# A change to a kernel

A Trainium2 kernel in Tile. Each change is traced through the code before it is run; then its result is given, and at the end why.

## The inputs

From the reference program:

~~~python
D_MODEL = 1024
BATCH = 1
SEQ = 1024
DEPTH = 1
GRID_W = 64
NA_HEAD_DIM = 64
NA_WIDTH = D_MODEL // 2
NA_HEADS = NA_WIDTH // NA_HEAD_DIM
NA_KH = 8
NA_KW = 16
GLA_HEADS = 4
GLA_VAL_WIDTH = D_MODEL - NA_WIDTH
GLA_DV = GLA_VAL_WIDTH // GLA_HEADS
GLA_DK = GLA_DV // 2
GLA_KEY_WIDTH = GLA_HEADS * GLA_DK
GLA_GATE_RANK = 16
GLA_GATE_NORM = 16.0
GLA_CHUNK = 64
D_MIX = NA_WIDTH + GLA_VAL_WIDTH
D_FF = 4 * D_MODEL
IN_SPLITS = [NA_WIDTH, NA_WIDTH, NA_WIDTH,
             GLA_KEY_WIDTH, GLA_KEY_WIDTH, GLA_VAL_WIDTH, GLA_VAL_WIDTH,
             GLA_GATE_RANK, GLA_GATE_RANK]
D_IN = sum(IN_SPLITS)
EPS = 1e-6
kernel_name = "hybrid_natten_gla_encoder_block"
_drawn_inputs = setup_inputs
def setup_inputs(seed: int = 0) -> dict:
    key = jax.random.key(seed)
    ks = jax.random.split(key, 16)
    nrm = lambda k, shape, s: jax.random.normal(k, shape, jnp.float32) * s
    L = DEPTH
    return {
        "x": nrm(ks[0], (BATCH, SEQ, D_MODEL), 1.0),
        "ln_mix_g": 1.0 + nrm(ks[1], (L, D_MODEL), 0.02),
        "w_in": nrm(ks[2], (L, D_MODEL, D_IN), D_MODEL ** -0.5),
        "na_rpb": nrm(ks[3], (L, NA_HEADS, 2 * NA_KH - 1, 2 * NA_KW - 1), 0.02),
        "gla_gate_up_fwd": nrm(ks[4], (L, GLA_GATE_RANK, GLA_KEY_WIDTH), GLA_GATE_RANK ** -0.5),
        "gla_gate_bias_fwd": nrm(ks[5], (L, GLA_KEY_WIDTH), 0.1),
        "gla_gate_up_bwd": nrm(ks[6], (L, GLA_GATE_RANK, GLA_KEY_WIDTH), GLA_GATE_RANK ** -0.5),
        "gla_gate_bias_bwd": nrm(ks[7], (L, GLA_KEY_WIDTH), 0.1),
        "gla_norm_g": 1.0 + nrm(ks[8], (L, GLA_DV), 0.02),
        "w_out": nrm(ks[9], (L, D_MIX, D_MODEL), D_MIX ** -0.5),
        "ln_ff_g": 1.0 + nrm(ks[10], (L, D_MODEL), 0.02),
        "w_ff1": nrm(ks[11], (L, D_MODEL, D_FF), D_MODEL ** -0.5),
        "w_ff2": nrm(ks[12], (L, D_FF, D_MODEL), D_FF ** -0.5),
        "ln_final_g": 1.0 + nrm(ks[13], (D_MODEL,), 0.02),
    }
def setup_inputs(seed=0):
    import zlib
    import numpy as np
    out = dict(_drawn_inputs(seed))
    spreads = {}
    factors = {'ln_mix_g': 2.951,
     'na_rpb': 41.136,
     'gla_gate_bias_fwd': 4.035,
     'gla_gate_bias_bwd': 4.263,
     'gla_norm_g': 6.445,
     'ln_ff_g': 10.278,
     'ln_final_g': 7.498}
    for name, (base, spread) in spreads.items():
        noise = np.random.default_rng([zlib.crc32(name.encode()), seed]).standard_normal(out[name].shape)
        drawn = base * np.exp(spread * noise) if base else spread * noise
        out[name] = __import__('jax').numpy.asarray(drawn.astype(out[name].dtype))
    for name, factor in factors.items():
        out[name] = (out[name] * factor).astype(out[name].dtype)
    return out
~~~

## The kernel

This version passes the check below. Parts that the changes do not touch are left out, as marked.

~~~python
from contextlib import ExitStack
import numpy as np
import concourse.bass as bass
import concourse.tile as tile
from concourse import mybir
from concourse._compat import with_exitstack
from concourse.masks import make_identity
F32 = mybir.dt.float32
F32R = mybir.dt.float32r
U32 = mybir.dt.uint32
AF = mybir.ActivationFunctionType
ALU = mybir.AluOpType
PSUM = bass.MemoryType.PSUM
DRAM = bass.MemoryType.DRAM
P = 128
D = 1024
T = 1024
H = 512
NK = D // P
ROWS, COLS = 16, 64
NB = 8
CW = 8
NH = 8
GH = 4
CH = 64
NCH = T // CH
FF = 4096
FCH = 4
EPS = 1e-6
LNSH = 2.0 ** -44
NEG = -1.0e36
GLA_PRE = 11
GLA_MID = 7
GLA_LATE = 8
GLA_FILL = (
# ... lines 36 to 40 left out
FILL_ORDER = (('v', 0), ('r', 0), ('v', 1), ('q', 1), ('r', 1), ('v', 2), ('v', 3), ('r', 3), ('r', 2), ('n', 0))
SOON = 200
SOON_W = 100
SOON_O = 100
SOON_V = 50
NA_PRE = 8
NA_LATE = 4
NA_NEXT = 1
NA_FILL = (
# ... lines 50 to 54 left out
WARM = 8
@with_exitstack
def block_kernel(ctx, tc, xT, g_mix, w_in, w_z, rpb, na_mask, gu, gb, g_gla, sel_f, sel_b,
                 rst, w_out, g_ff, w1, w2, g_fin, out):
    nc = tc.nc
    V, S, DMA, G = nc.vector, nc.scalar, nc.sync, nc.gpsimd
    L = "left"
    R = "right"
    pool = lambda name, side, bufs=1: tc.tile_pool(name=name, bufs=bufs, side=side)
    ps = ctx.enter_context(tc.tile_pool(name="ps", bufs=2, space=PSUM))
    dr = ctx.enter_context(tc.tile_pool(name="dr", bufs=1, space=DRAM))
    cst = ctx.enter_context(pool("cst", L))
    ctx.enter_context(pool("padl", L)).tile([P, 16], F32, tag="padl", name="padl")
    stg = ctx.enter_context(pool("stg", L, 2))
    ctx.enter_context(pool("padr", R)).tile([P, 24], F32, tag="padr", name="padr")
    def bank(tag, name):
        return ps.tile([P, H], F32, tag=tag, name=name)
    ident = cst.tile([P, P], F32, tag="ident", name="ident")
    make_identity(nc, ident)
    ones = cst.tile([P, P], F32, tag="ones", name="ones")
    V.memset(ones, 1.0)
    gmix = cst.tile([P, NK], F32, tag="gmix", name="gmix")
    gff = cst.tile([P, NK], F32, tag="gff", name="gff")
    gfin = cst.tile([P, NK], F32, tag="gfin", name="gfin")
    ggla = cst.tile([P, 1], F32, tag="ggla", name="ggla")
    gbs = cst.tile([P, GH], F32, tag="gbs", name="gbs")
# ... lines 81 to 83 left out
    small = cst.tile([P, 8], F32, tag="small", name="small")
# ... lines 85 to 91 left out
        def matmul(self, *args, **kw):
            tc.keep_in_program_order(nc.tensor.matmul(*args, **kw))
        def transpose(self, *args, **kw):
            tc.keep_in_program_order(nc.tensor.transpose(*args, **kw))
    PE = Ordered()
    class Fill:
        def __init__(self):
            self.gens, self.lates = [], []
        def add(self, gen, name=None):
            self.gens.append((gen, name))
        def later(self, steps, do, name):
            self.lates.append([steps, do, name])
        def step(self):
            try:
                next(self.gens[0][0])
            except StopIteration:
                self.gens.pop(0)
                return 0
            for t in self.lates:
                t[0] -= 1
            while self.lates and self.lates[0][0] <= 0:
                self.lates.pop(0)[1]()
            return 1
        def run(self, steps=1 << 30):
            while steps > 0 and self.gens:
                steps -= self.step()
        def at(self, table, *place):
            for i in place:
                table = table[i]
            self.run(table)
        def until(self, name):
            while any(n == name for _, n in self.gens):
                self.step()
            while any(t[2] == name for t in self.lates):
                self.lates.pop(0)[1]()
    def weights(block, eng=None):
        with tc.high_priority(offset=SOON_W):
            wf = stg.tile([P, D], F32, tag="wf", name="wf")
            DMA.dma_start(wf, block)
            return split(wf, eng)
    def split(wf, eng=None, steps=1):
        wh = stg.tile([P, D], F32R, tag="wh", name="wh")
        wl = stg.tile([P, D], F32R, tag="wl", name="wl")
        for i in range(steps):
            c = slice(i * D // steps, (i + 1) * D // steps)
            S.copy(wh[:, c], wf[:, c])
            (eng or V).tensor_tensor(wl[:, c], wf[:, c], wh[:, c].bitcast(F32), op=ALU.subtract)
        return wh, wl
    def product(dst, w, xh, xl, ks=range(NK), woff=0, first=True, last=True):
        wh, wl = w
        for k in ks:
            a = wh[:, woff + k * P: woff + (k + 1) * P]
            b = wl[:, woff + k * P: woff + (k + 1) * P]
            h, l = xh(k), xl(k)
            PE.matmul(dst, a, h, start=first and k == ks[0], stop=False)
            PE.matmul(dst, a, l, start=False, stop=False)
            PE.matmul(dst, b, h, start=False, stop=last and k == ks[-1])
            yield
    def run(gen):
        for _ in gen:
            pass
    def rstd_from(v, scale, wk, tag, n, tmp=None, bufs=1, y=None, split=False):
        if y is None:
            y = wk.tile([P, n], F32, tag=tag + "y", name=tag + "y")
        t = wk.tile([P, n], F32, tag=tmp or tag + "t", name=tag + "t", bufs=bufs)
        S.activation(t, v, AF.Ln, bias=epsb, scale=scale * LNSH)
        S.activation(y, t, AF.Exp, bias=expb, scale=-0.5)
        u = wk.tile([P, n], F32, tag=tmp or tag + "u", name=tag + "u", bufs=bufs)
        if split:
            V.tensor_scalar(u, v, -0.5 * scale, -0.5 * EPS, op0=ALU.mult, op1=ALU.add)
        else:
            S.activation(u, v, AF.Identity, bias=epsn, scale=-0.5 * scale)
        S.activation(t, y, AF.Square)
        V.tensor_tensor(t, t, u, op=ALU.mult)
        V.scalar_tensor_tensor(y, t, 1.5, y, op0=ALU.add, op1=ALU.mult)
        return y
    yg_pool = ctx.enter_context(ExitStack())
    yg_p = yg_pool.enter_context(pool("yg", L))
    yg = [yg_p.tile([P, T], F32, tag=f"yg{h}", name=f"yg{h}") for h in range(GH)]
    n_stack = ExitStack()
    n_p = n_stack.enter_context(pool("nT", R))
    nh = n_p.tile([P, NK, T], F32R, tag="nh", name="nh")
    nl = n_p.tile([P, NK, T], F32R, tag="nl", name="nl")
    rms = n_p.tile([P, T], F32, tag="rms", name="rms")
    def proj_part(d, w, c0, n):
        c = slice(c0, c0 + n)
        return product(d[:, c0 % H:c0 % H + n], w, lambda k: nh[:, k, c], lambda k: nl[:, k, c])
    def proj(blk, evac):
        w = weights(w_in[blk], G)
        for hf in range(2):
            d = bank("mm", f"proj{blk}_{hf}")
            yield from proj_part(d, w, hf * H, H)
            evac(hf, d)
# ... lines 185 to 187 left out
    zT = g0.tile([P, T], F32R, tag="zT", name="zT")
    guh = g0.tile([P, GH * P], F32R, tag="guh", name="guh")
    gul = g0.tile([P, GH * P], F32R, tag="gul", name="gul")
    rsts = g0.tile([P, H], F32, tag="rsts", name="rsts")
    qd, kd = {}, {}
    def qk_evac(g, which):
        dic, sc, t = ((qd, 0.125, "q"), (kd, 1.0, "k"))[which]
        for i in range(2):
            dic[2 * g + i] = g0.tile([P, T], F32, tag=f"{t}d{i}", name=f"{t}d{2*g+i}")
        def ev(hf, d):
            c = slice(hf * H, (hf + 1) * H)
            for i in range(2):
                dst = dic[2 * g + i]
                a, b = (slice(0, 64), slice(64, 128))[::1 - 2 * i]
                V.scalar_tensor_tensor(dst[a, c], d[a, :], sc, rms[a, c], op0=ALU.mult, op1=ALU.mult)
                S.copy(dst[b, c], dst[a, c])
        return ev
    Q = 256
    with pool("x", R) as xp:
        xq, wf0 = [], []
        wzf = xp.tile([P, NK, 32], F32, tag="wzf", name="wzf")
        wz = xp.tile([P, NK, P], F32R, tag="wz", name="wz")
        V.memset(wz.bitcast(U32), 0)
        guf = xp.tile([P, GH * P], F32, tag="guf", name="guf")
        def load_x(q):
            xs = xp.tile([P, NK, Q], F32, tag="xs", name="xs", bufs=4)
            for k0, k1 in ((0, 2), (2, 4), (4, 6), (6, 8)) if q == 0 else ((0, 4), (4, 8)):
                DMA.dma_start(xs[:, k0:k1, :], xT[:, k0:k1, q * Q:(q + 1) * Q])
            xq.append(xs)
        def load_w(blk):
            wf = stg.tile([P, D], F32, tag="wf", name="wf")
            for c in (slice(0, D // 2), slice(D // 2, D)):
                DMA.dma_start(wf[:, c], w_in[blk, :, c])
            wf0.append(wf)
        def do_x(q):
            sl = slice(q * Q, (q + 1) * Q)
            xs = xq[q]
            for k in range(NK):
                S.activation(nh[:, k, sl], xs[:, k, :], AF.Copy, scale=gmix[:, k:k + 1])
                V.scalar_tensor_tensor(nl[:, k, sl], xs[:, k, :], gmix[:, k:k + 1],
                                       nh[:, k, sl].bitcast(F32), op0=ALU.mult, op1=ALU.subtract)
# ... lines 229 to 243 left out
        def z_mm(q):
            hf, o = divmod(q * Q, H)
            if o == 0:
                zb[hf] = bank("mm", f"z{hf}")
            for k in range(NK):
                c = slice(q * Q, (q + 1) * Q)
                PE.matmul(zb[hf][:, o:o + Q], wz[:, k, :], nh[:, k, c], start=k == 0, stop=False)
                PE.matmul(zb[hf][:, o:o + Q], wz[:, k, :], nl[:, k, c], start=False, stop=k == NK - 1)
        def z_evac(hf):
            c = slice(hf * H, (hf + 1) * H)
            zf = xp.tile([64, H], F32, tag="zf", name="zf")
            V.tensor_tensor(zf, zb[hf][0:64, :], rms[0:64, c], op=ALU.mult)
            S.copy(zT[0:64, c], zf)
            V.tensor_tensor(zT[64:128, c], zf, zT[0:64, c].bitcast(F32), op=ALU.subtract)
        def qk_mm(bb, tag, w, q):
            hf, o = divmod(q * Q, H)
            if o == 0:
                bb[hf] = bank(tag, f"{tag}b{hf}")
            run(proj_part(bb[hf], w, q * Q, Q))
        warm = bank("mm", "warm")
        for _ in range(WARM):
# ... lines 265 to 304 left out
        V.tensor_tensor(gul, guf, guh.bitcast(F32), op=ALU.subtract)
        q_ev(1, qb[1])
        k_ev(1, kb[1])
    def perm(t, hf):
        return t.rearrange("p (b r c) -> p b r c", b=NB, r=ROWS)[:, :, hf * 8:(hf + 1) * 8, :]
    def nat(d):
        return d.rearrange("p (r b c) -> p b r c", r=8, b=NB)
    def na_proj(p, nm, parts, tmp):
        def ev(hf, d):
            t = tmp()
# ... lines 315 to 327 left out
    q0 = [yn_p.tile([P, T], F32R, tag=f"yn{2 + i}", name=f"q0{i}") for i in range(2)]
    rpb1 = dr.tile([CW, NH, 3, 31, CW], F32, tag="rpb1", name="rpb1")
    rpb2 = dr.tile([P, NH, 3, P], F32, tag="rpb2", name="rpb2")
    def bias_cols(cs):
        for c in cs:
            for dl in range(3):
                o = 8 * dl + 7 - c
                DMA.dma_start(rpb1[c, :, dl, :, :], rpb[:, :, o:o + CW])
    def bias_rows(rs):
        for r in rs:
            DMA.dma_start(rpb2[r * CW:(r + 1) * CW].rearrange("c h d a -> c (h d) a"),
                          rpb1[:, :, :, 15 - r:31 - r, :].rearrange("c h d a b -> c (h d) (a b)"))
    with pool("gla", R) as gp:
# ... lines 341 to 343 left out
        def gla_v(h):
            vt = gp.tile([P, NCH // 2, P], F32, tag="vtok", name=f"vtok{h}", bufs=2)
            vtok[h] = vt
            def ev(hf, d):
                tmp = gp.tile([P, H], F32, tag="g1", name="vtmp", bufs=2)
                with tc.high_priority(offset=SOON):
                    V.tensor_tensor(tmp, d, rms[:, hf * H:(hf + 1) * H], op=ALU.mult)
                def transposes():
                    tb = bank("t", f"vt{h}_{hf}")
                    for i in range(4):
                        PE.transpose(tb[:, i * P:(i + 1) * P], tmp[:, i * P:(i + 1) * P], ident)
                    S.copy(vt[:, hf * 4:(hf + 1) * 4, :], tb.rearrange("p (a b) -> p a b", a=4))
                fill.later(GLA_LATE, transposes, ("v", h))
            yield from proj(4 + h, ev)
        def gla_r(h):
            def ev(hf, d):
                c = slice(hf * H, (hf + 1) * H)
                t = gp.tile([P, H], F32, tag="g0", name="rt", bufs=2)
                m = gp.tile([P, H], F32, tag="g1", name="rm", bufs=2)
# ... lines 363 to 376 left out
        def make_masks():
            selF = gp.tile([P, 1, P], F32, tag="selF", name="selF")
            selB = gp.tile([P, 1, P], F32, tag="selB", name="selB")
            G.dma_start(selF, sel_f)
            G.dma_start(selB, sel_b)
            asb = [gp.tile([P, 4, P], F32, tag=f"asb{i}", name=f"asb{i}") for i in range(2)]
            for a in asb:
                G.memset(a, 0.0)
            masks.extend([selF, selB, asb])
        def gla_gates(h, between=0):
            b = g0.tile([P, T], F32, tag="b", name=f"b{h}")
            for hf in range(2):
# ... lines 389 to 393 left out
                t = gp.tile([P, H], F32, tag="g0", name="lt", bufs=2)
                m = gp.tile([P, H], F32, tag="g1", name="lm", bufs=2)
# ... lines 396 to 405 left out
        def gla_keys(h, b):
            b3 = b.rearrange("p (n c) -> p n c", c=CH)
            kD = g0.tile([P, T], F32, tag="kD", name=f"kD{h}")
            dec = gp.tile([P, NCH], F32, tag="dec", name=f"dec{h}", bufs=2)
            bl = gp.tile([P, NCH], F32, tag="bl", name=f"bl{h}")
# ... lines 411 to 417 left out
            qD = gp.tile([P, T], F32, tag="qD", name=f"qD{h}", bufs=2)
            kI = gp.tile([P, T], F32, tag="kI", name=f"kI{h}", bufs=2)
# ... lines 420 to 424 left out
        def gla_ktok(h, kD):
            kt = g0.tile([P, NCH // 2, P], F32, tag="kt", name=f"kt{h}", bufs=2)
            for hf in range(2):
                tb = bank("t", f"kt{h}_{hf}")
                for i in range(4):
                    j = hf * 4 + i
                    PE.transpose(tb[:, i * P:(i + 1) * P], kD[:, j * P:(j + 1) * P], ident)
                S.copy(kt[:, hf * 4:(hf + 1) * 4, :], tb.rearrange("p (a b) -> p a b", a=4))
            st = gp.tile([P, NCH, P], F32, tag="st", name=f"st{h}")
            G.memset(st[0:64, 0, :], 0.0)
            G.memset(st[64:128, NCH - 1, :], 0.0)
            return kt, st
        def gla_contrib(h, kt, st, hf):
            cb = [bank("s", f"c{h}_{hf}_{i}") for i in range(2)]
            for i in range(8):
# ... lines 440 to 451 left out
        def gla_within(h, hf, qD, kI):
            selF, selB, asb = masks
            a = [bank("s", f"a{h}_{hf}_{i}") for i in range(2)]
            for i in range(4):
                j = hf * 4 + i
                for dr_ in range(2):
                    o = 64 * dr_
                    PE.matmul(a[dr_][:, i * P:(i + 1) * P], kI[o:o + 64, j * P:(j + 1) * P],
                              qD[o:o + 64, j * P:(j + 1) * P], start=True, stop=True)
            for sel, src in ((selF, a[0]), (selB, a[1])):
                V.copy_predicated(asb[hf], sel.bitcast(U32).to_broadcast([P, 4, P]),
                                  src.rearrange("p (a b) -> p a b", a=4))
        def gla_scan(dec, st):
            for i in range(1, NCH - 1):
                V.scalar_tensor_tensor(st[0:64, i + 1, :], st[0:64, i, :], dec[0:64, i:i + 1],
                                       st[0:64, i + 1, :], op0=ALU.mult, op1=ALU.add)
                j = NCH - 1 - i
                V.scalar_tensor_tensor(st[64:128, j - 1, :], st[64:128, j, :], dec[64:128, j:j + 1],
                                       st[64:128, j - 1, :], op0=ALU.mult, op1=ALU.add)
        def gla_intra(h, hf):
            ob = bank("o", f"o{h}_{hf}")
            for i in range(4):
                PE.matmul(ob[:, i * P:(i + 1) * P], vtok[h][:, hf * 4 + i, :], masks[2][hf][:, i, :],
                          start=i == 0, stop=False, skip_group_check=True)
            return ob
        def gla_inter(hf, ob, st, qD):
            for i in range(8):
                n = hf * 8 + i
                PE.matmul(ob[:, i * CH:(i + 1) * CH], st[:, n, :], qD[:, n * CH:(n + 1) * CH],
                          start=False, stop=i == 7, skip_group_check=True)
            sq = gp.tile([P, H], F32, tag="g0", name="osq", bufs=2)
            S.activation(sq, ob, AF.Square)
            return sq
        def gla_norm(h, hf, ob, sq):
            c = slice(hf * H, (hf + 1) * H)
            v = bank("t", f"ov{h}_{hf}")
            PE.matmul(v, ones, sq, start=True, stop=True)
            r = rstd_from(v, 1.0 / P, gp, "n", H, "g1", 2)
            if (h, hf) in gated:
                V.tensor_tensor(r, yg[h][:, c], r, op=ALU.mult)
            V.tensor_tensor(yg[h][:, c], r, ob, op=ALU.mult)
            normed.add((h, hf))
        def gla_qk(g):
            for which, blk in ((0, g), (1, 2 + g)):
                yield from proj(blk, qk_evac(g, which))
        def first_q(_):
            return na_proj(0, "q", q0, lambda: gp.tile([P, H], F32, tag="g1", name="qt", bufs=2))
        def go(n):
            fill.run(n)
# ... lines 501 to 541 left out
    yn = [yn_q.tile([P, T], F32, tag=f"yn{h}", name=f"yn{h}") for h in range(2)]
    KO = (4, 5, 6, 7, 0, 1, 2, 3)
    yhl, vhl = {}, {}
    yk = lambda k: yn[k] if k < 4 else yg[k - 4]
    half = lambda pl, name: pl.tile([P, NK, 2, H], F32R, tag="half", name=name)
    def to_parts(hf, ks, eng):
        c = slice(hf * H, (hf + 1) * H)
        t = yhl[hf]
        for k in ks:
            i = KO.index(k)
            S.copy(t[:, i, 0, :], yk(k)[:, c])
            (eng if i % 2 else V).tensor_tensor(t[:, i, 1, :], yk(k)[:, c], t[:, i, 0, :].bitcast(F32), op=ALU.subtract)
    def out_mm(o, hf, w, ks):
        t = yhl[hf]
        return product(o, w, lambda k: t[:, KO.index(k), 0, :], lambda k: t[:, KO.index(k), 1, :], ks=ks)
    def sums(hf, d, ks, eng=None, w=None, ahead=()):
        w = w or weights(w_out[d], eng)
        o = bank("mm", f"op{hf}_{d}")
        for i, _ in enumerate(out_mm(o, hf, w, ks)):
            to_parts(hf, ahead[i:i + 1], G)
            yield
        add(hf, d, o)
    def add(hf, d, o):
        c = slice(hf * H, (hf + 1) * H)
        with tc.high_priority(offset=SOON_O):
            V.tensor_tensor(hT[:, d, c], hT[:, d, c], o, op=ALU.add)
    with pool("na", L) as ap, pool("qkv", L) as qp:
        msk = ap.tile([P, 4, P], F32, tag="msk", name="msk")
        G.dma_start(msk, na_mask)
        def bias_for(p):
            bt = ap.tile([P, 2, 7, P], F32, tag="bt", name=f"bt{p}")
            DMA.dma_start(bt[:, :, 0:3, :], rpb2[:, 2 * p:2 * p + 2, :, :])
            rows = msk[:, 3:4, :].to_broadcast([P, 2, P])
            for i in range(2):
                for o, src, m in ((3, 1, rows), (5, 0, rows), (0, 0, msk[:, 0:3, :])):
                    n = 3 if o == 0 else 2
                    V.scalar_tensor_tensor(bt[:, i, o:o + n, :], bt[:, i, src:src + n, :], 8.0, m,
                                           op0=ALU.mult, op1=ALU.add)
            return bt
        def qk_tiles(p):
            f = lambda pl, tag: pl.tile([P, T], F32R, tag=tag, name=f"{tag}p{p}")
            q = q0 if p == 0 else [f(yn_p, "yn3"), f(qp, "qc")] if p == 2 else [f(qp, "qa"), f(qp, "qb")]
            return q, [f(qp, f"k{i}{p % 2}") for i in range(3)]
        def na_v(p):
            vT = []
            def transposes():
                vhl[p] = ap.tile([P, NB, 2, P], F32R, tag="vhl", name=f"vhl{p}")
# ... lines 589 to 599 left out
            def ev(hf, d):
                if not hf:
                    vT.append(qp.tile([P, T], F32, tag=f"k2{1 - p % 2}", name=f"vT{p}"))
                with tc.high_priority(offset=SOON):
                    V.tensor_tensor(perm(vT[0], hf), nat(d), nat(rms[:, hf * H:(hf + 1) * H]), op=ALU.mult)
                if hf:
                    fill.later(NA_LATE, transposes, ("v", p))
            return proj(20 + p, ev)
        def softmax(p, b, q, k, bt):
# ... lines 609 to 618 left out
            sm = ap.tile([P, 2, 3], F32, tag="sm", name="sm", bufs=4)
            xs = []
            for i in range(2):
                x = ap.tile([P, 384], F32, tag="x", name="xsc", bufs=4)
# ... lines 623 to 652 left out
        def pv(p, kt, pt, ob):
            lo, hi = min(kt + 1, 3), max(kt - 1, 4)
            todo = [(0, kt, max(kt - 1, 0), lo)] if kt <= 4 else []
            if kt == 5:
                todo += [(1, 3, 4, 4), (1, 4, 4, 5)]
            if kt >= 5:
                todo.append((1, kt, hi, min(kt + 1, NB - 1)))
            for bk, k, a, b in todo:
                for i in range(2):
                    new = (i, bk) not in ob
                    if new:
                        ob[i, bk] = bank("o", f"no{p}_{i}_{bk}")
                    for part in range(2):
                        PE.matmul(ob[i, bk][:, (a % 4) * P:(b % 4 + 1) * P], vhl[p][:, k, i, :],
                                  pt[i][part][:, k % 3, a - k + 1:b - k + 2, :],
                                  start=new and part == 0,
                                  stop=part == 1 and k == min(4 * bk + 4, NB - 1),
                                  skip_group_check=True)
            if kt in (4, NB - 1):
                for i in range(2):
                    evac_o(p, i, bk, ob[i, bk])
        def evac_o(p, i, bk, o):
            tmp = qp.tile([P, H], F32, tag="qt", name="otmp", bufs=2)[0:64, :]
            S.copy(tmp, o[64:128, :])
            dst = yn[p][i * 64:(i + 1) * 64, :].rearrange("p (r b c) -> p b r c", r=ROWS, b=NB)
            pr = lambda t: t.rearrange("p (b r c) -> p b r c", b=4, r=ROWS)
            V.tensor_tensor(dst[:, 4 * bk:4 * bk + 4], pr(o[0:64, :]), pr(tmp), op=ALU.add)
        qt = lambda: qp.tile([P, H], F32, tag="qt", name="qt", bufs=2)
# ... lines 681 to 686 left out
        for p in range(NH // 2):
            if p > 1:
                yn.append(yn_p.tile([P, T], F32, tag=f"yn{p}", name=f"yn{p}"))
# ... lines 690 to 694 left out
            pt = [[ap.tile([P, 3, 3, P], F32R, tag=f"pt{i}{j}", name=f"pt{p}{i}{j}") for j in range(2)]
                  for i in range(2)]
            ob = {}
            for b in range(NB):
# ... lines 699 to 715 left out
                if b == 2 and p + 1 == NH // 2:
                    n_stack.close()
                    hT = ctx.enter_context(pool("h", R)).tile([P, NK, T], F32, tag="hT", name="hT")
# ... lines 719 to 724 left out
            pv(p, NB - 1, pt, ob)
    a2 = ctx.enter_context(pool("a2", R))
    a3 = yg_pool.enter_context(pool("a3", L))
    yp = ctx.enter_context(pool("op", R, 2))
    n2, acc = {0: half(a2, "n2_0")}, {}
    def ff_in(hf, d):
        c = slice(hf * H, (hf + 1) * H)
        sq = yp.tile([P, H], F32, tag="sq", name="sq2")
        if d == 0:
            acc[hf] = sq = yp.tile([P, H], F32, tag="acc", name=f"acc{hf}")
        S.activation(sq, hT[:, d, c], AF.Square)
        S.activation(n2[hf][:, d, 0, :], hT[:, d, c], AF.Copy, scale=gff[:, d:d + 1])
        if d:
            (V if hf else G).tensor_tensor(acc[hf], acc[hf], sq, op=ALU.add)
        V.scalar_tensor_tensor(n2[hf][:, d, 1, :], hT[:, d, c], gff[:, d:d + 1],
                               n2[hf][:, d, 0, :].bitcast(F32), op0=ALU.mult, op1=ALU.subtract)
    def ff_rstd(hf):
        v = bank("t", f"v2_{hf}")
        PE.matmul(v, ones, acc[hf], start=True, stop=True)
        rstd_from(v, 1.0 / D, yp, "rs", H, "sq", 2, y=acc[hf])
    DMA.dma_start(hT[:, :, H:T], xT[:, :, H:T])
    yhl[1] = half(a3, "y1")
    fill.run()
    w10 = weights(w_out[0], G)
    wf = stg.tile([P, D], F32, tag="wf", name="wf")
# ... lines 750 to 755 left out
    run(sums(1, 0, KO, w=w10))
    for d in range(NK):
        o = bank(("t", "s", "o")[d % 3], f"opl_{d}")
        t = yhl[0][:, NK - 1]
        run(product(o, wk, lambda k: t[:, 0, :], lambda k: t[:, 1, :], ks=(0,), woff=d * P))
        add(0, d, o)
        ff_in(0, d)
    n2[1] = half(a1, "n2_1")
    ff_in(1, 0)
    for d in range(1, NK):
        run(sums(1, d, KO, V if d < 4 else G))
        ff_in(1, d)
        if d == 3:
            ff_rstd(0)
    yg_pool.close()
    with pool("u", L) as up:
        nchunk = FF // P // FCH
        us = {}
        def ff1_part(c, j, hf, w):
            s = slice(hf * H, (hf + 1) * H)
            uh, ul = us[c, j]
            d = bank("mm" if hf else "s", f"u{c}_{j}_{hf}")
            run(product(d, w, lambda k: n2[hf][:, k, 0, :], lambda k: n2[hf][:, k, 1, :]))
            u = up.tile([P, H], F32, tag="u", name="u", bufs=2)
            V.scalar_tensor_tensor(u, d, 0.0, acc[hf], op0=ALU.max, op1=ALU.mult)
            S.activation(u, u, AF.Square)
            S.copy(uh[:, s], u)
            V.tensor_tensor(ul[:, s], u, uh[:, s].bitcast(F32), op=ALU.subtract)
        def ff1(c):
            for j in range(0, FCH, 2):
                ws = []
                for i in (j, j + 1):
                    ws.append(weights(w1[c * FCH + i]))
                    us[c, i] = (up.tile([P, T], F32R, tag="uh", name="uh", bufs=2 * FCH),
                                up.tile([P, T], F32R, tag="ul", name="ul", bufs=2 * FCH))
                if c == j == 0:
                    ff1_part(c, 0, 0, ws[0])
                    ff1_part(c, 1, 0, ws[1])
                    ff_rstd(1)
                    ff1_part(c, 0, 1, ws[0])
                    ff1_part(c, 1, 1, ws[1])
                else:
                    for i in range(2):
                        for hf in range(2):
                            ff1_part(c, j + i, hf, ws[i])
        def ff2_part(c, s, d, w):
            n = s.stop - s.start
            o = bank("o" if d % 2 else "t", f"f2_{c}_{d}_{s.start}")
            run(product(o[:, :n], w, lambda k: us[c, k][0][:, s], lambda k: us[c, k][1][:, s],
                        ks=range(FCH), woff=(d % 2) * FCH * P))
            V.tensor_tensor(hT[:, d, s], hT[:, d, s], o[:, :n], op=ALU.add)
        def ff2(c):
            for dp in range(NK // 2):
                w = weights(w2[c * (NK // 2) + dp])
                for d in (2 * dp, 2 * dp + 1):
                    for hf in range(2):
                        ff2_part(c, slice(hf * H, (hf + 1) * H), d, w)
        ff1(0)
        for c in range(1, nchunk):
            ff1(c)
            ff2(c - 1)
        wlast = []
        for dp in range(NK // 2):
            wf = stg.tile([P, D], F32, tag="wf", name="wf")
            DMA.dma_start(wf, w2[(nchunk - 1) * (NK // 2) + dp])
            wh = up.tile([P, T], F32R, tag="uh", name="uh", bufs=2 * FCH)
            wl = up.tile([P, T], F32R, tag="ul", name="ul", bufs=2 * FCH)
            S.copy(wh, wf)
            V.tensor_tensor(wl, wf, wh.bitcast(F32), op=ALU.subtract)
            wlast.append((wh, wl))
        def finish(c0, n, acc, sq):
            c = slice(c0, c0 + n)
            v = bank("mm", f"vf_{c0}")
            PE.matmul(v[:, :n], ones, acc, start=True, stop=False)
            PE.matmul(v[:, :n], ones, sq, start=False, stop=True)
            r = rstd_from(v[:, :n], 1.0 / D, up, "f", n, "sq", 3, split=True)
            yield
            for k0, k1, eng in ((0, 2, V), (2, 4, V), (6, 8, G), (4, 5, V), (5, 6, V)):
                for k in range(k0, k1):
                    (eng if c0 != H else G).tensor_tensor(hT[:, k, c], hT[:, k, c], r, op=ALU.mult)
                tc.keep_in_program_order(DMA.dma_start(out[:, k0:k1, c], hT[:, k0:k1, c]))
                yield
        before = iter(())
        for c0, n in ((0, H), (H, Q), (H + Q, Q)):
            c = slice(c0, c0 + n)
            acc = up.tile([P, n], F32, tag="acc", name=f"facc{c0}")
            for d in range(NK):
                ff2_part(nchunk - 1, c, d, wlast[d // 2])
                if d == 0:
                    S.activation(acc, hT[:, d, c], AF.Square)
                else:
                    sq = up.tile([P, n], F32, tag="sq", name="fsq", bufs=3)
                    S.activation(sq, hT[:, d, c], AF.Square)
                    if d < NK - 1:
                        V.tensor_tensor(acc, acc, sq, op=ALU.add)
                S.activation(hT[:, d, c], hT[:, d, c], AF.Copy, scale=gfin[:, d:d + 1])
                if d > 0:
                    next(before, None)
            before = finish(c0, n, acc, sq)
        for _ in before:
            pass
def _layout(x, ln_mix_g, w_in, na_rpb, gla_gate_up_fwd, gla_gate_bias_fwd, gla_gate_up_bwd,
            gla_gate_bias_bwd, gla_norm_g, w_out, ln_ff_g, w_ff1, w_ff2, ln_final_g):
    f = np.float32
    col = lambda g: np.ascontiguousarray(np.asarray(g).reshape(NK, P).T)
    def blocks(w):
        n = w.shape[1] // P
        return np.ascontiguousarray(
            w.reshape(NK, P, n, P).transpose(2, 1, 0, 3).reshape(n, P, D))
    w = np.asarray(w_in)[0]
    order = np.concatenate([np.arange(1536, 3072), np.arange(0, 1536)])
    w2 = np.asarray(w_ff2)[0]
    nchunk = FF // P // FCH
    w2b = w2.reshape(nchunk, FCH, P, NK // 2, 2, P).transpose(0, 3, 2, 4, 1, 5)
    gu = np.zeros((P, GH, P), f)
    for o in (0, 32, 64, 96):
        gu[o:o + 16, :, 0:64] = np.asarray(gla_gate_up_fwd)[0].reshape(16, GH, 64)
        gu[o + 16:o + 32, :, 64:128] = np.asarray(gla_gate_up_bwd)[0].reshape(16, GH, 64)
    gb = np.concatenate([np.asarray(gla_gate_bias_fwd)[0].reshape(GH, 64).T,
                         np.asarray(gla_gate_bias_bwd)[0].reshape(GH, 64).T], axis=0)
    qr, qc = np.divmod(np.arange(P), CW)
    r0 = np.clip(qr - 4, 0, ROWS - 8)
    kr, kc = np.divmod(np.arange(P), CW)
    rowok = (kr[None] >= r0[:, None]) & (kr[None] < r0[:, None] + 8)
    msk = np.zeros((P, 4, P), bool)
    for dl in range(3):
        j = 8 * dl + kc[None]
        msk[:, dl] = rowok & (j >= qc[:, None]) & (j < qc[:, None] + 16)
    msk[:, 3] = rowok
    tok = np.arange(P)
    same = (tok[:, None] // CH) == (tok[None] // CH)
    selF = same & (tok[:, None] <= tok[None])
    selB = same & (tok[:, None] > tok[None])
    rst = np.ones((P, H), f)
    rst[0:64, 0::CH] = 0.0
    rst[64:128, CH - 1::CH] = 0.0
    return dict(
        xT=np.ascontiguousarray(np.asarray(x)[0].T.reshape(NK, P, T).transpose(1, 0, 2)),
        g_mix=col(ln_mix_g),
        w_in=blocks(w[:, order]),
        w_z=np.ascontiguousarray(w[:, 3072:3104].reshape(NK, P, 32).transpose(1, 0, 2)),
        rpb=np.ascontiguousarray(np.pad(np.asarray(na_rpb)[0], ((0, 0), (8, 8), (0, 0)))),
        na_mask=np.where(msk, f(0), f(NEG)).astype(f),
        gu=gu.reshape(P, GH * P),
        gb=np.ascontiguousarray(gb),
        g_gla=np.ascontiguousarray(np.asarray(gla_norm_g)[0].reshape(P, 1)),
        sel_f=selF.astype(f).reshape(P, 1, P), sel_b=selB.astype(f).reshape(P, 1, P), rst=rst,
        w_out=blocks(np.asarray(w_out)[0]),
        g_ff=col(ln_ff_g),
        w1=blocks(np.asarray(w_ff1)[0]),
        w2=np.ascontiguousarray(w2b.reshape(nchunk * NK // 2, P, D)),
        g_fin=col(ln_final_g),
    )
_ORDER = ["xT", "g_mix", "w_in", "w_z", "rpb", "na_mask", "gu", "gb", "g_gla", "sel_f", "sel_b",
          "rst", "w_out", "g_ff", "w1", "w2", "g_fin"]
def kernel(**inputs):
# ... lines 912 to 916 left out
    for name in _ORDER:
        a = host[name]
        arrays[f"in_{name}"] = a
        args.append(nc.dram_tensor(f"in_{name}", a.shape, mybir.dt.from_np(a.dtype),
                                   kind="ExternalInput").ap())
    args.append(nc.dram_tensor("out_0", (P, NK, T), F32, kind="ExternalOutput").ap())
# ... lines 923 to 928 left out
~~~

## The check

Each version is built for the chip and then run in the instruction-level simulator with its race detector on. The run must end, and the outputs must be finite and agree with the reference within bounds. A version can fail by a data race, a semaphore race, a deadlock, NaN or inf, wrong values, a read of memory that it has not written, or a refusal by the build. The simulator fills memory that was never written with NaN and refuses most reads of bytes that still belong to an earlier tile. Tile gives a tile its slot at its first write; tiles of one tag take their slots in the order in which the code first writes them, while other ready work may be reordered; a deadlock over slots is found when the kernel is built.

## Change 1, to the kernel above

~~~diff
--- before.py
+++ after.py
@@ -65,7 +65,8 @@
     dr = ctx.enter_context(tc.tile_pool(name="dr", bufs=1, space=DRAM))
     cst = ctx.enter_context(pool("cst", L))
     ctx.enter_context(pool("padl", L)).tile([P, 16], F32, tag="padl", name="padl")
-    stg = ctx.enter_context(pool("stg", L, 2))
+    stg_stack = ExitStack()
+    stg = stg_stack.enter_context(pool("stg", L, 2))
     ctx.enter_context(pool("padr", R)).tile([P, 24], F32, tag="padr", name="padr")
     def bank(tag, name):
         return ps.tile([P, H], F32, tag=tag, name=name)
@@ -725,23 +726,28 @@
             pv(p, NB - 1, pt, ob)
     a2 = ctx.enter_context(pool("a2", R))
     a3 = yg_pool.enter_context(pool("a3", L))
-    yp = ctx.enter_context(pool("op", R, 2))
-    n2, acc = {0: half(a2, "n2_0")}, {}
+    yp_stack = ExitStack()
+    yp = yp_stack.enter_context(pool("op", R, 2))
+    n0, acc = half(a2, "n0"), {}
     def ff_in(hf, d):
         c = slice(hf * H, (hf + 1) * H)
-        sq = yp.tile([P, H], F32, tag="sq", name="sq2")
         if d == 0:
             acc[hf] = sq = yp.tile([P, H], F32, tag="acc", name=f"acc{hf}")
+        else:
+            sq = yp.tile([P, H], F32, tag="sq", name="sq2")
         S.activation(sq, hT[:, d, c], AF.Square)
-        S.activation(n2[hf][:, d, 0, :], hT[:, d, c], AF.Copy, scale=gff[:, d:d + 1])
         if d:
             (V if hf else G).tensor_tensor(acc[hf], acc[hf], sq, op=ALU.add)
-        V.scalar_tensor_tensor(n2[hf][:, d, 1, :], hT[:, d, c], gff[:, d:d + 1],
-                               n2[hf][:, d, 0, :].bitcast(F32), op0=ALU.mult, op1=ALU.subtract)
-    def ff_rstd(hf):
+    def ff_sum(hf):
         v = bank("t", f"v2_{hf}")
         PE.matmul(v, ones, acc[hf], start=True, stop=True)
-        rstd_from(v, 1.0 / D, yp, "rs", H, "sq", 2, y=acc[hf])
+        return v
+    def normed_h(dst, hf, d, r):
+        V.scalar_tensor_tensor(dst, hT[:, d, hf * H:(hf + 1) * H], gff[:, d:d + 1], r,
+                               op0=ALU.mult, op1=ALU.mult)
+    def to_two(h, l, x, eng=None):
+        S.copy(h, x)
+        (eng or V).tensor_tensor(l, x, h.bitcast(F32), op=ALU.subtract)
     DMA.dma_start(hT[:, :, H:T], xT[:, :, H:T])
     yhl[1] = half(a3, "y1")
     fill.run()
@@ -760,100 +766,234 @@
         run(product(o, wk, lambda k: t[:, 0, :], lambda k: t[:, 1, :], ks=(0,), woff=d * P))
         add(0, d, o)
         ff_in(0, d)
-    n2[1] = half(a1, "n2_1")
     ff_in(1, 0)
     for d in range(1, NK):
         run(sums(1, d, KO, V if d < 4 else G))
         ff_in(1, d)
-        if d == 3:
-            ff_rstd(0)
+        if d == 1:
+            r0 = rstd_from(ff_sum(0), 1.0 / D, yp, "rs", H, "sq", 2, y=acc[0])
+            for k in range(NK):
+                nf = yp.tile([P, H], F32, tag="nf", name="nf")
+                normed_h(nf, 0, k, r0)
+                to_two(n0[:, k, 0, :], n0[:, k, 1, :], nf)
     yg_pool.close()
-    with pool("u", L) as up:
-        nchunk = FF // P // FCH
-        us = {}
-        def ff1_part(c, j, hf, w):
-            s = slice(hf * H, (hf + 1) * H)
-            uh, ul = us[c, j]
-            d = bank("mm" if hf else "s", f"u{c}_{j}_{hf}")
-            run(product(d, w, lambda k: n2[hf][:, k, 0, :], lambda k: n2[hf][:, k, 1, :]))
-            u = up.tile([P, H], F32, tag="u", name="u", bufs=2)
-            V.scalar_tensor_tensor(u, d, 0.0, acc[hf], op0=ALU.max, op1=ALU.mult)
-            S.activation(u, u, AF.Square)
-            S.copy(uh[:, s], u)
-            V.tensor_tensor(ul[:, s], u, uh[:, s].bitcast(F32), op=ALU.subtract)
-        def ff1(c):
-            for j in range(0, FCH, 2):
-                ws = []
-                for i in (j, j + 1):
-                    ws.append(weights(w1[c * FCH + i]))
-                    us[c, i] = (up.tile([P, T], F32R, tag="uh", name="uh", bufs=2 * FCH),
-                                up.tile([P, T], F32R, tag="ul", name="ul", bufs=2 * FCH))
-                if c == j == 0:
-                    ff1_part(c, 0, 0, ws[0])
-                    ff1_part(c, 1, 0, ws[1])
-                    ff_rstd(1)
-                    ff1_part(c, 0, 1, ws[0])
-                    ff1_part(c, 1, 1, ws[1])
+    stg_stack.close()
+    late = lambda name: tc.tile_pool(name=name, bufs=1, side=L, reuse_waits="tile")
+    mu = ctx.enter_context(late("mu"))
+    mw = ctx.enter_context(late("mw"))
+    KW = {1: "A11", 2: "A12", 3: "S4", 4: "A22", 5: "S1", 6: "S2", 7: "S3"}
+    KB = {1: "B11", 2: "B21", 3: "B22", 4: "T4", 5: "T1", 6: "T2", 7: "T3"}
+    nchunk = FF // P // FCH
+    HP = H
+    class Quarters:
+        def __init__(self, src):
+            self.src, self.t = src, {}
+            for q in ("A11", "A21", "A12", "A22"):
+                self.load(q)
+        def load(self, q):
+            t = mw.tile([P, D], F32, tag="raw", name=q, bufs=5)
+            with tc.high_priority(offset=SOON_W):
+                DMA.dma_start(t, self.src[("A11", "A12", "A21", "A22").index(q)])
+            self.t[q] = t
+        def sums(self):
+            t = self.t
+            G.tensor_tensor(t["A11"], t["A11"], t["A21"], op=ALU.subtract)
+            t["S3"] = t["A11"]
+            t["S2"] = mw.tile([P, D], F32, tag="raw", name="S2", bufs=5)
+            G.tensor_tensor(t["S2"], t["A22"], t["S3"], op=ALU.subtract)
+            G.tensor_tensor(t["A21"], t["A21"], t["A22"], op=ALU.add)
+            t["S1"] = t["A21"]
+        def parts(self, key, i):
+            t = self.t
+            if key != "A11" and "S3" not in t:
+                self.sums()
+            if key == "S4" and key not in t:
+                G.tensor_tensor(t["S2"], t["A12"], t["S2"], op=ALU.subtract)
+                t["S4"] = t["S2"]
+            ph = mw.tile([P, HP], F32R, tag="ph", name="ph", bufs=3)
+            pl = mw.tile([P, HP], F32R, tag="pl", name="pl", bufs=3)
+            to_two(ph, pl, t[key][:, i * HP:(i + 1) * HP])
+            return ph, pl
+    def ub(name):
+        return mu.tile([P, H], F32, tag="ub", name=name, bufs=9)
+    def uparts(x, eng):
+        uh = mu.tile([P, H], F32R, tag="uh", name="uh", bufs=3)
+        ul = mu.tile([P, H], F32R, tag="ul", name="ul", bufs=3)
+        to_two(uh, ul, x, eng)
+        return uh, ul
+    npt = {"B11": (n0, 0), "B21": (n0, 4)}
+    first, last = lambda p: p in (1, 2, 5), lambda p: p in (4, 3, 2)
+    class First:
+        order = (1, 2, 6, 5, 7, 3, 4)
+        def __init__(self, c):
+            self.w, self.u, self.b = Quarters(w1[c]), {}, {}
+            self.sums = {}
+        def prep(self, p, i):
+            return self.w.parts(KW[p], i)
+        def mm(self, p, g, w):
+            if first(p):
+                self.b[p in (1, 6, 7, 4), g] = bank("mm" if p == 1 else "s", f"u{p}_{g}")
+            o = self.b[p in (1, 6, 7, 4), g]
+            t, k0 = npt[KB[p]]
+            for k in range(4):
+                for a, x in ((w[0], 0), (w[0], 1), (w[1], 0)):
+                    PE.matmul(o, a[:, k * P:(k + 1) * P], t[:, k0 + k, x, :], start=first(p) and k == x == 0 and a is w[0],
+                              stop=k == 3 and a is w[1], skip_group_check=True)
+            self.evac(p, g, o)
+        def evac(self, p, g, o):
+            u = self.u
+            if p in (1, 5, 6, 4):
+                k = {1: "B11", 5: "B22", 6: "B12", 4: "B21"}[p]
+                u[k, g] = ub(f"u{k}{g}")
+                if p == 4:
+                    S.activation(u[k, g], o, AF.Relu)
+                    S.activation(u[k, g], u[k, g], AF.Square)
                 else:
-                    for i in range(2):
-                        for hf in range(2):
-                            ff1_part(c, j + i, hf, ws[i])
-        def ff2_part(c, s, d, w):
-            n = s.stop - s.start
-            o = bank("o" if d % 2 else "t", f"f2_{c}_{d}_{s.start}")
-            run(product(o[:, :n], w, lambda k: us[c, k][0][:, s], lambda k: us[c, k][1][:, s],
-                        ks=range(FCH), woff=(d % 2) * FCH * P))
-            V.tensor_tensor(hT[:, d, s], hT[:, d, s], o[:, :n], op=ALU.add)
-        def ff2(c):
-            for dp in range(NK // 2):
-                w = weights(w2[c * (NK // 2) + dp])
-                for d in (2 * dp, 2 * dp + 1):
-                    for hf in range(2):
-                        ff2_part(c, slice(hf * H, (hf + 1) * H), d, w)
-        ff1(0)
-        for c in range(1, nchunk):
-            ff1(c)
-            ff2(c - 1)
-        wlast = []
-        for dp in range(NK // 2):
-            wf = stg.tile([P, D], F32, tag="wf", name="wf")
-            DMA.dma_start(wf, w2[(nchunk - 1) * (NK // 2) + dp])
-            wh = up.tile([P, T], F32R, tag="uh", name="uh", bufs=2 * FCH)
-            wl = up.tile([P, T], F32R, tag="ul", name="ul", bufs=2 * FCH)
-            S.copy(wh, wf)
-            V.tensor_tensor(wl, wf, wh.bitcast(F32), op=ALU.subtract)
-            wlast.append((wh, wl))
-        def finish(c0, n, acc, sq):
-            c = slice(c0, c0 + n)
-            v = bank("mm", f"vf_{c0}")
-            PE.matmul(v[:, :n], ones, acc, start=True, stop=False)
-            PE.matmul(v[:, :n], ones, sq, start=False, stop=True)
-            r = rstd_from(v[:, :n], 1.0 / D, up, "f", n, "sq", 3, split=True)
-            yield
-            for k0, k1, eng in ((0, 2, V), (2, 4, V), (6, 8, G), (4, 5, V), (5, 6, V)):
-                for k in range(k0, k1):
-                    (eng if c0 != H else G).tensor_tensor(hT[:, k, c], hT[:, k, c], r, op=ALU.mult)
-                tc.keep_in_program_order(DMA.dma_start(out[:, k0:k1, c], hT[:, k0:k1, c]))
-                yield
-        before = iter(())
-        for c0, n in ((0, H), (H, Q), (H + Q, Q)):
-            c = slice(c0, c0 + n)
-            acc = up.tile([P, n], F32, tag="acc", name=f"facc{c0}")
-            for d in range(NK):
-                ff2_part(nchunk - 1, c, d, wlast[d // 2])
-                if d == 0:
-                    S.activation(acc, hT[:, d, c], AF.Square)
-                else:
-                    sq = up.tile([P, n], F32, tag="sq", name="fsq", bufs=3)
-                    S.activation(sq, hT[:, d, c], AF.Square)
-                    if d < NK - 1:
-                        V.tensor_tensor(acc, acc, sq, op=ALU.add)
-                S.activation(hT[:, d, c], hT[:, d, c], AF.Copy, scale=gfin[:, d:d + 1])
-                if d > 0:
-                    next(before, None)
-            before = finish(c0, n, acc, sq)
-        for _ in before:
-            pass
+                    S.copy(u[k, g], o)
+            else:
+                t = u[{2: "B11", 7: "B22", 3: "B12"}[p], g]
+                V.tensor_tensor(t, t, o, op=ALU.add)
+                V.scalar_tensor_tensor(t, t, 0.0, t, op0=ALU.max, op1=ALU.mult)
+    class Second:
+        order = (1, 5, 6, 3, 7, 2, 4)
+        def __init__(self, c, u):
+            self.w, self.u, self.b, self.c = Quarters(w2[c]), u, {}, c
+        def prep(self, p, i):
+            u, key = self.u, KB[p]
+            if (key, i) not in u:
+                b11, b12, b21, b22 = (u[k, i] for k in ("B11", "B12", "B21", "B22"))
+                if key == "T1":
+                    u[key, i] = ub("T1")
+                    G.tensor_tensor(u[key, i], b12, b11, op=ALU.subtract)
+                    G.tensor_tensor(b12, b22, b12, op=ALU.subtract)
+                    u["T3", i] = b12
+                elif key == "T2":
+                    G.tensor_tensor(b11, b11, u["T3", i], op=ALU.add)
+                    u[key, i] = b11
+                elif key == "T4":
+                    G.tensor_tensor(b21, b21, u["T2", i], op=ALU.subtract)
+                    u[key, i] = b21
+            return self.w.parts(KW[p], i), uparts(u[key, i], V if i else G)
+        def mm(self, p, i, wu, s=slice(0, H)):
+            (wh, wl), (uh, ul) = wu
+            for j in range(4):
+                k = (p in (1, 6, 7, 4), j)
+                if first(p) and i == 0:
+                    self.b[k] = bank(("o", "t")[j // 2] if p == 1 else ("mm", "s")[j // 2], f"f{p}_{j}")
+                o = self.b[k]
+                for n, (a, x) in enumerate(((wh, uh), (wh, ul), (wl, uh))):
+                    PE.matmul(o[:, s], a[:, j * P:(j + 1) * P], x[:, s], start=first(p) and i == n == 0,
+                              stop=i == 1 and n == 2, skip_group_check=True)
+                if i:
+                    self.evac(p, j, o, s)
+        def evac(self, p, j, o, s):
+            for d, c0 in {1: ((j, 0),), 5: ((j + 4, H),), 6: ((j, H),), 3: ((j, H),),
+                          7: ((j + 4, H),), 2: ((j, 0),), 4: ((j + 4, 0),)}[p]:
+                c = slice(c0 + s.start, c0 + s.stop)
+                V.tensor_tensor(hT[:, d, c], hT[:, d, c], o[:, s], op=ALU.add)
+    halves = []
+    def stage(st):
+        halves.extend((st, p, i) for p in st.order for i in range(2))
+    ready, done = [], [0]
+    def prep_to(n):
+        while len(ready) < min(n, len(halves)):
+            st, p, i = halves[len(ready)]
+            ready.append(st.prep(p, i))
+    def go_on(n, ahead=2):
+        for _ in range(n):
+            k = done[0]
+            prep_to(k + 1 + ahead)
+            st, p, i = halves[k]
+            st.mm(p, i, ready[k])
+            ready[k] = None
+            done[0] += 1
+    f1 = First(0)
+    stage(f1)
+    go_on(2, 1)
+    v1 = ff_sum(1)
+    r1 = ub("r1")
+    rstd_from(v1, 1.0 / D, mu, "rs", H, "uh", 3, y=r1)
+    yp_stack.close()
+    n3 = ctx.enter_context(late("n3"))
+    nt = half(a1, "nt")
+    npt["T2"], npt["T3"] = (nt, 0), (nt, 4)
+    for key in ("T1", "B22", "T4"):
+        npt[key] = (n3.tile([P, 4, 2, H], F32R, tag=key, name=key), 0)
+    def place(key, k):
+        t, k0 = npt[key]
+        return t[:, k0 + k, 0, :], t[:, k0 + k, 1, :]
+    def temp(name):
+        return mu.tile([P, H], F32, tag="ul", name=name, bufs=3)
+    b12, b22 = {}, {}
+    for k in range(4):
+        b12[k] = ub("b12") if k < 2 else mu.tile([P, H], F32, tag="uh", name="b12", bufs=3)
+        b22[k] = ub("b22")
+        normed_h(b12[k], 1, k, r1)
+        normed_h(b22[k], 1, k + 4, r1)
+        b11, t3 = temp("b11"), temp("t3")
+        G.tensor_tensor(b11, n0[:, k, 0, :].bitcast(F32), n0[:, k, 1, :].bitcast(F32), op=ALU.add)
+        V.tensor_tensor(t3, b22[k], b12[k], op=ALU.subtract)
+        V.tensor_tensor(t3, t3, b11, op=ALU.add)
+        to_two(*place("T2", k), t3)
+    for k in range(4):
+        b11 = temp("b11")
+        G.tensor_tensor(b11, n0[:, k, 0, :].bitcast(F32), n0[:, k, 1, :].bitcast(F32), op=ALU.add)
+        G.tensor_tensor(b11, b12[k], b11, op=ALU.subtract)
+        to_two(*place("T1", k), b11)
+    for k in range(4):
+        G.tensor_tensor(b12[k], b22[k], b12[k], op=ALU.subtract)
+        to_two(*place("T3", k), b12[k])
+    for k in range(4):
+        to_two(*place("B22", k), b22[k])
+    for k in range(4):
+        b21, t2 = temp("b21"), temp("t2")
+        G.tensor_tensor(b21, n0[:, k + 4, 0, :].bitcast(F32), n0[:, k + 4, 1, :].bitcast(F32), op=ALU.add)
+        G.tensor_tensor(t2, nt[:, k, 0, :].bitcast(F32), nt[:, k, 1, :].bitcast(F32), op=ALU.add)
+        V.tensor_tensor(b21, b21, t2, op=ALU.subtract)
+        to_two(*place("T4", k), b21)
+    for c in range(nchunk):
+        f2 = Second(c, f1.u)
+        go_on(12 if c == 0 else 14)
+        if c + 1 < nchunk:
+            stage(f2)
+            f1 = First(c + 1)
+            stage(f1)
+            go_on(14)
+    stage(f2)
+    Q = 256
+    fc = {}
+    def square(c0, n, k):
+        c = slice(c0, c0 + n)
+        new = c0 not in fc
+        sq = mu.tile([P, n], F32, tag="ub", name="fsq", bufs=9)
+        S.activation(sq, hT[:, k, c], AF.Square)
+        if new:
+            fc[c0] = sq
+        else:
+            V.tensor_tensor(fc[c0], fc[c0], sq, op=ALU.add)
+        S.activation(hT[:, k, c], hT[:, k, c], AF.Copy, scale=gfin[:, k:k + 1])
+    def finish(c0, n, engs):
+        c = slice(c0, c0 + n)
+        v = bank("s", f"vf_{c0}")
+        PE.matmul(v[:, :n], ones, fc[c0], start=True, stop=True)
+        r = rstd_from(v[:, :n], 1.0 / D, mu, "f", n, "ub", 9, split=True, y=ub("fy")[:, :n])
+        for k in range(0, NK, 2):
+            for i in (k, k + 1):
+                engs[k // 2].tensor_tensor(hT[:, i, c], hT[:, i, c], r, op=ALU.mult)
+            tc.keep_in_program_order(DMA.dma_start(out[:, k:k + 2, c], hT[:, k:k + 2, c]))
+    go_on(10)
+    for k in range(NK):
+        square(H, H, k)
+    go_on(2)
+    finish(H, H, (G, V, G, G))
+    k = done[0]
+    prep_to(k + 2)
+    for c0 in (0, Q):
+        for i in range(2):
+            f2.mm(4, i, ready[k + i], slice(c0, c0 + Q))
+        for d in range(NK):
+            square(c0, Q, d)
+        finish(c0, Q, (V, V, G, V))
 def _layout(x, ln_mix_g, w_in, na_rpb, gla_gate_up_fwd, gla_gate_bias_fwd, gla_gate_up_bwd,
             gla_gate_bias_bwd, gla_norm_g, w_out, ln_ff_g, w_ff1, w_ff2, ln_final_g):
     f = np.float32
@@ -864,9 +1004,9 @@
             w.reshape(NK, P, n, P).transpose(2, 1, 0, 3).reshape(n, P, D))
     w = np.asarray(w_in)[0]
     order = np.concatenate([np.arange(1536, 3072), np.arange(0, 1536)])
-    w2 = np.asarray(w_ff2)[0]
     nchunk = FF // P // FCH
-    w2b = w2.reshape(nchunk, FCH, P, NK // 2, 2, P).transpose(0, 3, 2, 4, 1, 5)
+    w1q = np.asarray(w_ff1)[0].reshape(2, 4, P, nchunk, 2, 2, P).transpose(3, 4, 0, 2, 5, 1, 6)
+    w2q = np.asarray(w_ff2)[0].reshape(nchunk, 2, 2, P, 2, 4, P).transpose(0, 4, 1, 3, 2, 5, 6)
     gu = np.zeros((P, GH, P), f)
     for o in (0, 32, 64, 96):
         gu[o:o + 16, :, 0:64] = np.asarray(gla_gate_up_fwd)[0].reshape(16, GH, 64)
@@ -902,8 +1042,8 @@
         sel_f=selF.astype(f).reshape(P, 1, P), sel_b=selB.astype(f).reshape(P, 1, P), rst=rst,
         w_out=blocks(np.asarray(w_out)[0]),
         g_ff=col(ln_ff_g),
-        w1=blocks(np.asarray(w_ff1)[0]),
-        w2=np.ascontiguousarray(w2b.reshape(nchunk * NK // 2, P, D)),
+        w1=np.ascontiguousarray(w1q.reshape(nchunk, 4, P, D)),
+        w2=np.ascontiguousarray(w2q.reshape(nchunk, 4, P, D)),
         g_fin=col(ln_final_g),
     )
 _ORDER = ["xT", "g_mix", "w_in", "w_z", "rpb", "na_mask", "gu", "gb", "g_gla", "sel_f", "sel_b",
~~~

### Trace

1. Hunks in order.
- `stg` moves into `stg_stack`, so it can be closed.
- `yp` moves into `yp_stack`. `n2` becomes `n0`. `ff_in` keeps only the squares. `ff_sum`, `normed_h` and `to_two` are new, and `ff_rstd` goes.
- At `d == 1` half 0 is normalized into `n0` through tag `nf`.
- After `yg_pool.close()`: `stg_stack.close()`, then pools `mu` (`ub` 9, `uh` 3, `ul` 3) and `mw` (`raw` 5, `ph` 3, `pl` 3), later `n3`. The feed-forward becomes seven-product block multiplication in `First` and `Second`, driven by `halves`, `prep_to` and `go_on`, on banks mm, s, o, t.
- The final norm is rewritten over tag `ub`.
- `_layout`: w1 and w2 become (8, 4, 128, 1024) quarters.

2. Host layout. `w1q` has axes (chunk, column half, row half, p, i, k, m), so the quarter index is 2*column half + row half. `load` uses index order A11, A12, A21, A22, where A is the transposed weight. A12 is then output half 0 and contraction half 1, which is index 1. Columns are i*512 + k*128 + m, and `parts` takes `i * HP` with `mm` taking `k * P`. `w2q` gives (chunk, output half, contraction half, p, i, j, m), which matches `Second.mm`. The indexing agrees.

3. Algebra. S3 = A11-A21, S2 = A22-S3, S1 = A21+A22, S4 = A12-S2. T1 = B12-B11, T3 = B22-B12, T2 = B11+T3, T4 = B21-T2. In `First`, the True bank holds P1, then +P6, +P7, +P4, and the False bank holds P2, then P5, P5+P3. The evacuations give B11 = P1+P2, B22 = P5+(P1+P6+P7), B12 = (P1+P6)+(P5+P3), B21 = P1+P6+P7+P4. With T4 of the reversed sign the plus is right. `Second.evac` adds the same sums into `hT`: p 6 and 3 into (j, H), p 5 and 7 into (j+4, H). Values are right if it runs.

4. PSUM. Does a `start` clear another open group? Each accumulator is its own `[P, H]` F32 tile of 2 KiB, one bank. In `First` the mm pair stays open from p = 1 to p = 4 while s is taken for p = 2 and again for p = 5, after the p = 2 evacuation. In `Second` o and t hold the True set and mm and s the False set: eight banks, two per tag. By the Trainium skill's PSUM page `first_mm` clears only its own bank, so the groups do not meet.

5. `ub`, nine slots, at the first pass. `go_on(2, 1)` writes u B11 for g = 0 and 1 (2), `r1` makes 3, `b12` for k < 2 adds 2, `b22` adds 4: total 9. `b12` for k = 2, 3 sits in `uh` beside one free slot. The rstd temporaries in `uh` are done by then. The next `ub` is B12 of p = 6, which needs a release; `r1` is last read by the normed tiles. In `Second`, 8 u tiles plus T1 for i = 0 make 9, and T1 for i = 1 waits on the first T1's `uparts`, which need no further `ub`. That closes.

6. Space, late stage. L: mu 24 KiB of ub, uh and 6 KiB of ul (30 in all), mw 20+6+6 = 32, n3 3*16 = 48. R: hT 32, n0 32, plus 32 for `nt` in `a1`. Sum 206 KiB = 210944 bytes, against about 208 KiB = 212992 usable. Visible `cst`: ident and ones 1024, gmix, gff and gfin 96, ggla 4, gbs 16, small 32; padl 64 and padr 96. That is 1332, giving 212276. Lines 81 to 83 are left out, so the total cannot be completed; it is tight but not shown to exceed the limit.

7. `raw`, five slots. For one `Quarters`: `__init__` writes A11, A21, A12, A22, and `sums` later writes a fifth tile, S2. When is `sums` called for First(0)? `go_on(2, 1)`: at k = 0 `prep_to(2)`, at k = 1 `prep_to(3)`. Half 2 is (p = 2, i = 0) with key A12, so `if key != "A11" and "S3" not in t` fires. All five tiles of First(0) are written before the loop, in slots 1 to 5.

8. c = 0: `f2 = Second(c, f1.u)` issues four `raw` loads before `go_on(12)`. They wait for First(0) releases: A21 (as S1) after p = 5, A11 (as S3) after p = 7, A12 and S2 around p = 3, A22 after p = 4. First(0) needs no more `raw`, so five slots come free; Second(0) takes four of them. During `go_on(12)`, `halves` has 14 entries, so `min(n, len(halves))` stops preparation at First(0). Second(0)'s `sums` has not been called.

9. Next, in code order: `stage(f2)`, then `f1 = First(c + 1)`, whose `Quarters` writes four further `raw` tiles, then `stage(f1)`, then `go_on(14)`. There k = 14 gives `prep_to(17)`: halves 14 and 15 are p = 1 with A11, and half 16 is (p = 5, i = 0) with key S1, which calls `sums` and first writes Second(0)'s S2. The first-write order of tag `raw` is therefore Second(0) A11, A21, A12, A22; First(1) A11, A21, A12, A22; Second(0) S2.

10. Slots in that order: Second(0) holds four. First(1) A11 takes the fifth. First(1) A21 needs a release. Can any Second(0) tile be released before S2 exists?
- A11 becomes S3, read by `G.tensor_tensor(t["S2"], t["A22"], t["S3"], ...)` and by p = 7.
- A21 becomes S1, through an add written after S2, and is read at p = 5.
- A12 is read with S2 for S4 and at p = 2.
- A22 is read to form S2 and at p = 4.

None is released. First(1) A11 is read by preparation of half 28, and again by its own `sums`, so it stays too.

11. Could S2 overtake First(1) A21? Tiles of one tag are first written in code order, so S2 stands behind First(1) A21, A12 and A22. A21 waits for a release whose last reader depends on S2, and S2 waits for A21. `tc.high_priority(offset=SOON_W)` only moves the loads earlier and does not reverse this.

12. Does `ready` run ahead enough on a later trip to escape? At c = 0, `go_on(14)` ends with k = 27 and `prep_to(30)`, reaching only halves 28 and 29, First(1) p = 1. Its `sums` would again follow Second(1)'s four loads. The pattern repeats, so the excess of nine live tiles over five slots is systematic.

13. Remaining places. `finish` uses `fc[c0]` after all eight squares, and `fc` tiles in `ub` come after the u tiles are spent. `nf` is written by `normed_h` before `to_two` reads it. GpSimd operands in the new code are all SBUF, as the skill's PSUM page demands. `ones` and `acc` feed `ff_sum` as before.

14. Weighing: the arithmetic holds, and space is near the limit with unseen bytes. The slot cycle on `raw` between Second(0) S2 and First(1) A21 is met on every schedule, and is the kind found when the kernel is built. The forecast is a deadlock, with a space refusal as the lesser alternative.

Verdict before the run: it deadlocks (chance of passing: 8 in 100).

### Result

The version deadlocked.

~~~text
DeadlockException: Deadlock detected!
Tile A12_5377 (needed by I-5378, InstDMACopy from kernel.py::796) is waiting for a slot of tag 'raw' of pool 'mw' (bufs=5); all of that tag's slots are held by A11_5146, A11_5373, A12_5150, A21_5375, A22_5152.
Tile uh_5530 (needed by I-5532, InstTensorCopy from kernel.py::749) is waiting for a slot of tag 'uh' (without tag= or offset=, a tile's tag is its name) of pool 'mu' (bufs=3); all of that tag's slots are held by uh_5460, uh_5485, uh_5510.
If the tiles on a line above must be live at the same time, raise bufs= for their tag or give some of them another tag.
  line 1063, in kernel: with tile.TileContext(nc) as tc:
~~~

## Trying a fix

Steps 9 to 11 found it: Second(0) still holds A11_5146, A12_5150 and A22_5152, and First(1) holds A11_5373 and A21_5375, so A12_5377 waits ahead of S2. Step 10 kept A21 too long: it is released after p = 5. The uh line follows, because p = 6 needs S2.

~~~diff
--- before.py
+++ after.py
@@ -791,4 +791,6 @@
             for q in ("A11", "A21", "A12", "A22"):
                 self.load(q)
+            self.t["S2"] = mw.tile([P, D], F32, tag="raw", name="S2", bufs=5)
+            G.tensor_tensor(self.t["S2"], self.t["A22"], self.t["A11"], op=ALU.subtract)
         def load(self, q):
             t = mw.tile([P, D], F32, tag="raw", name=q, bufs=5)
@@ -800,6 +802,5 @@
             G.tensor_tensor(t["A11"], t["A11"], t["A21"], op=ALU.subtract)
             t["S3"] = t["A11"]
-            t["S2"] = mw.tile([P, D], F32, tag="raw", name="S2", bufs=5)
-            G.tensor_tensor(t["S2"], t["A22"], t["S3"], op=ALU.subtract)
+            G.tensor_tensor(t["S2"], t["S2"], t["A21"], op=ALU.add)
             G.tensor_tensor(t["A21"], t["A21"], t["A22"], op=ALU.add)
             t["S1"] = t["A21"]
~~~

Each Quarters now writes its five raw tiles in a row, so none of its own tiles stands behind the next one's loads, and every release depends only on its own preparation. A11 stays intact for p = 1, and S2 = A22 - A11 + A21 differs only in rounding. Space is unchanged. The risk left is a second fault hidden so far: the late pools, the ub slots or the final norm. Chance of passing: 77 in 100.

The patched version passed the check.

The run confirms that writing S2 with its own four loads removes the deadlock and that nothing hidden fails; the patched version was not run on a chip. It cures the fault. It gives up a prefetch: S2 takes the fifth `raw` slot before the next A11 can. "every release depends only on its own preparation" is too strong: `ph` and `pl` slots come free through earlier matmuls. Writing S2 in the loop, before each next `Quarters`, is another place, not run.

## Why change 1 failed

The rule decides: tiles of one tag get slots in the order in which the code first writes them, a rule of Tile's slot allocation. A later tile of the tag cannot pass an earlier one, even when its result is what would release the slots.

Before the change a streamed weight block used tag `wf`. In the printed code it was read into tiles of other tags (`wh` and `wl` in `split`, `uh` and `ul` for `wlast`), so releasing a `wf` slot never needed a `wf` tile written later.

On a chip. The build stops while the instructions are being ordered, so no program exists and nothing reaches a chip.

The trace in hindsight. The forecast was right, and steps 9 to 11 reached the cause.

Step 10, "None is released": false. The message's holders omit `Second(0)`'s A21; S1 does not need S2.

Step 11, "A21 waits for a release whose last reader depends on S2": false. `First(1)`'s A21 holds a slot, and its A12 waits.

Step 12, "nine live tiles": false. `Second(0)`'s A21 is gone, leaving eight at the stop: five held, and `First(1)`'s A12 and A22 and `Second(0)`'s S2 waiting. That the pattern repeats at later trips was not run.

Step 13, "come after the u tiles are spent": false for the first of them. `square(H, H, k)` follows `go_on(10)`, before p = 4 is prepared, and that preparation still reads B21 and T2 (in B11's tile).

Step 14 repeats the wrong pair, "`First(1) A21`".

Recounted and right: step 5's nine `ub`, step 7's `prep_to`, and step 6's 212276 bytes as a sum of the declared sizes, without any padding of small tiles. Step 6's doubt over left-out lines is settled: the patched version keeps the five `raw` slots, 20 KiB, and builds.

To carry over. When a scratch tile shares a tag with prefetched loads, list the tag's first writes in code order and check that the scratch tile, needed to release the older loads, does not come after the next set of loads, unless the tag has slots enough for those loads and the scratch tile beside the older ones.
